# A change to a kernel

A Trainium2 kernel in raw Bass. Each change is traced through the code before it is run; then its result is given, and at the end why.

## The inputs

From the reference program:

~~~python
D_MODEL = 1024
BATCH = 1
SEQ = 512
DEPTH = 2
CHUNK = 64
N_MIXERS = 4
RMS_EPS = 1e-6
A_HEADS = 16
A_HEAD_DIM = D_MODEL // A_HEADS
A_WIDTH = A_HEADS * A_HEAD_DIM
A_LEFT_CHUNKS = 8
A_BAND = (A_LEFT_CHUNKS + 1) * CHUNK
A_MAX_REL = 256
A_REL_SIZE = (CHUNK - 1) + A_MAX_REL + 1
SG_FF = 6 * D_MODEL
SG_HALF = SG_FF // 2
SG_GROUPS = 8
SG_WINDOW = 128
GLA_HEADS = 4
GLA_KEY_WIDTH = D_MODEL // 2
GLA_VALUE_WIDTH = D_MODEL
GLA_DK = GLA_KEY_WIDTH // GLA_HEADS
GLA_DV = GLA_VALUE_WIDTH // GLA_HEADS
GLA_GATE_RANK = 16
GLA_TAU = 16.0
GLA_IN_WIDTH = 2 * GLA_KEY_WIDTH + 2 * GLA_VALUE_WIDTH + GLA_GATE_RANK
SB_HEADS = 16
SB_HEAD_DIM = D_MODEL // SB_HEADS
SB_WIDTH = SB_HEADS * SB_HEAD_DIM
SB_BLOCK = 128
FFN_HIDDEN = 4 * D_MODEL
DEPTH_2 = 1
ATTN_WIDTH = 512
N_HEADS = 8
HEAD_DIM = 64
N_KV_GROUPS = 2
HEADS_PER_GROUP = N_HEADS // N_KV_GROUPS
KV_WIDTH = N_KV_GROUPS * HEAD_DIM
CMP_LEN = 32
CMP_STRIDE = 16
CMP_HIDDEN = 256
SEL_BLOCK = 64
SEL_TOPN = 16
def setup_inputs(seed=0):
    out = dict(first_inputs(seed))
    for name, value in second_inputs(seed + 1).items():
        if name != "x":
            out[name + "_2"] = value
    return out
def setup_inputs(seed=0):
    import zlib
    import numpy as np
    out = dict(_drawn_inputs(seed))
    spreads = {}
    factors = {'norm_mix': 3.529,
     'a_q_gain': 8.0,
     'a_k_gain': 8.0,
     'a_rel_bias': 3.118,
     'b_v_gain': 6.637,
     'b_b_s': 5.618,
     'b_ada_2': 8.0,
     'norm_g_2': 8.0,
     'q_norm_g_2': 8.0,
     'k_cmp_norm_g_2': 21.679,
     'k_slc_norm_g_2': 8.0,
     'k_win_norm_g_2': 8.0,
     'cmp_pos_k_2': 8.0,
     'cmp_pos_v_2': 8.0,
     'cmp_w1_k_2': 6.278,
     'cmp_w2_k_2': 6.613,
     'ssm_a_re_2': 64.0,
     'ssm_a_im_2': 64.0,
     'ssm_log_dt_2': 64.0,
     'ssm_b_re_2': 64.0,
     'ssm_b_im_2': 64.0,
     'ssm_c_re_2': 64.0,
     'ssm_c_im_2': 64.0,
     'glu_w_2': 3.521,
     'glu_b_2': 200.0}
    for name, (base, spread) in spreads.items():
        noise = np.random.default_rng([zlib.crc32(name.encode()), seed]).standard_normal(out[name].shape)
        drawn = base * np.exp(spread * noise) if base else spread * noise
        out[name] = __import__('jax').numpy.asarray(drawn.astype(out[name].dtype))
    for name, factor in factors.items():
        out[name] = (out[name] * factor).astype(out[name].dtype)
    return out
~~~

## The kernel

This version passes the check below. Parts that the changes do not touch are left out, as marked.

~~~python
import concourse.bass as bass
from concourse import mybir
from concourse.alu_op_type import AluOpType as ALU
from contextlib import ExitStack
import math
F32 = mybir.dt.float32
F32R = mybir.dt.float32r
ACT = mybir.ActivationFunctionType
AX = mybir.AxisListType
P = 128
T = 512
D = 1024
KT = D // P
TT = T // P
SLAB = 2048
# ... lines 16 to 26 left out
S_FFN0 = S_AOUT + N_AOUT
S_BV = S_FFN0 + N_FFN
S_BUO = S_BV + N_BV
S_FFN1 = S_BUO + N_BUO
# ... lines 31 to 42 stand in the diff
ADA2_TILES = 24
N_ADA = 2 * ADA_TILES + ADA2_TILES
ADA_FIRST = 12
ADA_QKV = 16
A_HEADS, HD = 16, 64
SG_HALF, SG_GROUPS = 3072, 8
H_HEADS, H_GROUPS, N_BR = 8, 2, 3
CMP_N, CMP_PAD = 31, 32
G_ALL, CH, ST, L = 32, 16, 64, 8
NCH = T // L
GB = 8
# ... lines 54 to 56 left out
def program(nc, I, out):
    ctx = ExitStack()
    with ctx:
        sems = {}
        def sem(name):
            if name not in sems:
                sems[name] = ctx.enter_context(nc.semaphore(name))
            return sems[name]
        def sb(name, shape, dt=F32):
            return ctx.enter_context(nc.sbuf_tensor(name, shape, dt))
        ARENA = nc.sbuf_base + 31 & ~31
        placed = [0]
        def at(name, offset, shape, dt=F32):
# ... lines 70 to 72 left out
        def seq(name, shape, dt=F32):
# ... lines 74 to 79 left out
        h_hi = seq("h_hi", [P, KT, T], F32R)
        h_lo = seq("h_lo", [P, KT, T], F32R)
        w_raw = seq("w_raw", [P, 2, SLAB])
        w_hi = seq("w_hi", [P, SLAB], F32R), seq("w_hi1", [P, SLAB], F32R)
        w_lo = seq("w_lo", [P, SLAB], F32R), seq("w_lo1", [P, SLAB], F32R)
# ... lines 85 to 91 left out
        eps = seq("eps", [P, 1])
# ... lines 93 to 105 left out
        pre = at("pre", 18 * K, [P, KT, T])
# ... lines 107 to 112 left out
        a_v = at("a_v", 32 * K, [P, TT, D])
# ... lines 114 to 127 left out
        za = at("za", 0, [P, 4, T])
        zs = at("zs", 8 * K, [P, 4, T])
        uT = at("uT", 16 * K, [P, 4, T])
        hq = at("hq", 24 * K, [P, 4, T])
        hqr = at("hqr", 32 * K, [P, 4, T])
        hk = at("hk", 40 * K, [P, 2, T])
# ... lines 134 to 145 left out
        crT = at("crT", 72 * K, [P, 2, T])
        bl_hi = at("bl_hi", 76 * K, [P, 16, 2 * CMP_PAD], F32R)
        bl_lo = at("bl_lo", 80 * K, [P, 16, 2 * CMP_PAD], F32R)
        bl = at("bl", 84 * K, [P, 16, 2 * CMP_PAD])
# ... lines 150 to 164 left out
        posT = seq("posT", [P, 2, 32])
        w2c = seq("w2c", [P, 2, 2, HD])
        hdn = seq("hdn", [P, 2, 2, 2 * CMP_PAD])
# ... lines 168 to 170 left out
        kst = seq("kst", [CMP_PAD, 4])
# ... lines 172 to 181 left out
        U = at("U", 24 * K, [NCH, G_ALL, L * CH])
        UT = at("UT", 40 * K, [P, G_ALL, NCH])
# ... lines 184 to 213 left out
        ps = [ctx.enter_context(nc.psum_tensor(f"ps{b}", [P, 512], F32)) for b in range(8)]
        block = ctx.enter_context(nc.Block())
        class Count:
            def __init__(self):
                self.at, self.turn, self.reg = {}, {}, None
# ... lines 219 to 221 left out
            def add(self, name, n=1):
                self.at[name] = self.at.get(name, 0) + n
                return self(name)
            def base(self, name):
                return self.at.get(name, 0)
# ... lines 227 to 233 left out
                    self.at[name] = before.get(name, 0) + turns * turn.get(name, 0)
                self.reg, self.turn = None, {}
        def ps_of(c):
            return ps[c.base("bank") % 8]
# ... lines 238 to 247 stand in the diff
                sp.dma_start(tile[:], I[name]).then_inc(sem("consts_in"), 16)
            q = ADA_FIRST // 4
            for i in range(4):
                sp.dma_start(ada_first[:, q * i:q * (i + 1), :], I["ada"][q * i:q * (i + 1)].rearrange("k p d -> p k d"))\
                  .then_inc(sem(f"first_in{i}"), 16)
            for s in range(2):
                sp.dma_start(w_raw[:, s, :], I["slabs"][s]).then_inc(sem(f"raw_in{s}"), 16)
            with sp.Fori(1, N_SLABS // 2) as i:
                for s in range(2):
                    sp.wait_ge(sem("lo_done"), i * 2 + (s - 1))
                    sp.dma_start(w_raw[:, s, :], I["slabs"][i * 2 + s]).then_inc(sem(f"raw_in{s}"), 16)
# ... lines 259 to 263 left out
        def _(gp):
            for s in range(2):
                gp.dma_start(cond[:, s, :], I["c"][s:s + 1, :].to_broadcast([P, D])).then_inc(sem("c_in"), 16)
            gp.memset(ones[:], 1.0).then_inc(sem("ones_set"), 1)
            gp.memset(eps[:], EPS).then_inc(sem("ones_set"), 1)
            def ada(k0, k1):
                for k in range(k0, k1):
                    if k >= ADA_FIRST + 2:
# ... lines 272 to 278 stand in the diff
                        gp.wait_ge(sem("s_done"), TT * (h - 2))
                    gp.dma_start(a_bias[:, h % 3, :], I["a_bias"][h]).then_inc(sem(f"bias_in{h % 3}"), 16)
                if h >= 2:
                    ada(16 + ADA_QKV + h - 2, 16 + ADA_QKV + h - 1)
            with gp.Fori(0, ADA_TILES // 2) as i:
                for s in range(2):
                    gp.wait_ge(sem("ada_used"), i * 2 + (ADA_TILES + s - 1))
                    gp.dma_start(ada_raw[:, s, :], I["ada"][i * 2 + (ADA_TILES + s)]).then_inc(sem(f"ada_in{s}"), 16)
            gp.wait_ge(sem("slab_used"), S_BV)
            gp.dma_start(b_ws[:], I["b_ws"]).then_inc(sem("bws_in"), 16)
            gp.dma_start(b_bs[:], I["b_bs"][0:1].to_broadcast([P, SG_GROUPS, P])).then_inc(sem("bws_in"), 16)
            with gp.Fori(0, ADA2_TILES // 2) as i:
                for s in range(2):
                    gp.wait_ge(sem("ada_used"), i * 2 + (2 * ADA_TILES + s - 1))
                    gp.dma_start(ada_raw[:, s, :], I["ada"][i * 2 + (2 * ADA_TILES + s)]).then_inc(sem(f"ada_in{s}"), 16)
# ... lines 294 to 310 left out
        def _(pe):
# ... lines 312 to 318 left out
            def three(o, w, x, start, stop, weights_move=False):
                for n, (a, b) in enumerate(((0, 0), (0, 1), (1, 0))):
                    l, r = (x[a], w[b]) if weights_move else (w[a], x[b])
                    last = mm(o, l, r, start=start and n == 0, stop=stop and n == 2)
                return last
            def slab_t(x, nk=KT, tiles=2, ready=None, first=True, final=True, after=None, banks=None, n=T):
                s = c.base("slab") % 2
                wait(pe, "lo_done", c("slab", 1))
                for m in range(tiles):
                    b = banks[m] if banks else bank()
                    for k in range(nk):
                        if ready and m == 0:
                            pe.wait_ge(sem(ready[0]), c(ready[1], k + 1))
                        if x is H and c.reg is None:
                            h_ready(k)
                        cols = slice((k * tiles + m) * P, (k * tiles + m + 1) * P)
                        last = three(b[:, 0:n], (w_hi[s][:, cols], w_lo[s][:, cols]), (x[0](k), x[1](k)),
                                     first and k == 0, final and k == nk - 1)
                    last.then_inc(sem("slab_used" if m == tiles - 1 else "acc_full"), 1)
                    if after:
                        after(m)
                if ready:
                    c.add(ready[1], nk)
                c.add("slab")
# ... lines 343 to 358 left out
                            last.then_inc(sem("slab_used"), 1)
                        elif half:
                            last.then_inc(sem("acc_full"), 1)
                    c.add("slab")
            def sums(k):
# ... lines 364 to 367 left out
                for t in range(TT):
                    last = mm(norm_bank[0][:, t:t + 1], sq_x[:, k % 2, t * P:(t + 1) * P], ones[:, 0:1], start=k == 0 and t == 0,
# ... lines 370 to 372 left out
            def spread():
                pe.wait_ge(sem("ndiag"), TT * c("norm"))
                b = bank()
                for t in range(TT):
                    last = mm(b[:, t * P:(t + 1) * P], ones[:], diag[:, t, :], start=True, stop=True)
# ... lines 378 to 394 left out
            def transposes(src, signal, parts=P):
                b, col = bank(), 0
                for a in src:
                    w = a.shape[0]
                    last = nc.tensor.transpose(b[0:a.shape[-1], col:col + w], a, ident[0:w, 0:w])
                    col += w
                last.then_inc(sem(signal), 1)
            def attention(units, score, value, pre, extra=lambda s: None):
                U = len(units)
                for s in range(U + 4):
# ... lines 405 to 410 left out
                    if 0 <= u < U:
# ... lines 412 to 416 left out
                        for j in range(0, n, P):
                            w = min(P, n)
                            last = nc.tensor.transpose(b[0:w, j:j + P], pt[:, u % 4, j:j + w], ident[:])
                        last.then_inc(sem(pre + "t_full"), 1)
                    u = s - 4
                    if 0 <= u < U:
                        pe.wait_ge(sem(pre + "pt_ready"), u + 1)
                        if u >= 2:
                            pe.wait_ge(sem(pre + "o_done"), u - 1)
                        n = score(units[u])[2]
                        pt, nb = (a_pt if pre == "" else h_pt), max(1, n // P)
                        for j in range(nb):
                            w = min(P, n)
# ... lines 430 to 435 stand in the diff
                    slab_t(H)
                for s in range(4):
                    slab_t(hid, ready=("hid_lo_done", "hid") if s == 0 else None)
                for _ in c.loop(pe, QUARTERS - 2, turn):
                    for _ in range(4):
                        slab_t(H)
                    for s in range(4):
                        slab_t(hid, ready=("hid_lo_done", "hid") if s == 0 else None)
                for _ in range(4):
                    slab_t(H)
                down_and_sums(hid, ready=("hid_lo_done", "hid"))
# ... lines 447 to 457 left out
                        transposes([a_qn[:, p % 2, t, b * P:(b + 1) * P] for t in range(TT)], "xp_full")
            pe.wait_ge(sem("acc_free"), c("bank"))
            def score_a(u):
# ... lines 461 to 467 stand in the diff
            pe.wait_ge(sem("xo_lo"), KT)
            down_and_sums(H)
            ffn()
            for _ in range(6):
                panel_natural()
            pe.wait_ge(sem("bws_masked"), 1)
            for ch in range(CHUNKS):
                for s in range(4):
                    def mix(m):
# ... lines 477 to 480 left out
                        for t in range(TT):
                            last = mm(b[:, t * P:(t + 1) * P], b_v[:, t, gm * P:(gm + 1) * P], b_ws[:, gm // 3, :], start=True, stop=True)
                        last.then_inc(sem("mix_full"), 1)
# ... lines 484 to 493 left out
            b = bank()
            for t in range(TT):
                for k in range(KT):
# ... lines 497 to 504 stand in the diff
            for i in range(4):
                transposes([h_qr[:, t, i * P:(i + 1) * P] for t in range(TT)], "hx_full")
            pe.wait_ge(sem("hk_done"), 1)
            for i in range(2):
                transposes([h_kr[:, t, i * P:(i + 1) * P] for t in range(TT)], "hx_full")
            for kind in range(2):
                pe.wait_ge(sem("bl_done"), kind + 1)
                bs = [bank(), bank()]
# ... lines 513 to 518 stand in the diff
                for g in range(H_GROUPS):
                    for m in range(2):
                        col = (kind * 2 + g) * HD
# ... lines 522 to 527 stand in the diff
            def score_h(u):
                i, g, it, br = u
                r, ts = slice(HD * g, HD * g + HD), slice(it * P, (it + 1) * P)
                if br == 0:
                    return hq[r, i, ts], kcT[r, :], CMP_PAD
                return hqr[r, i, ts], hk[r, br - 1, 0:P * (it + 1)], P * (it + 1)
# ... lines 534 to 540 stand in the diff
            pe.wait_ge(sem("hx_done"), 4)
            for ct in range(4):
                for jj in range(2):
                    transposes([uT[:, ct, :].rearrange("p (n j) -> p j n", j=L)[:, 4 * jj + j, :] for j in range(4)], "u_full")
# ... lines 545 to 548 left out
            for blk in range(NBLK):
# ... lines 550 to 553 left out
                for q in range(2):
                    b = bank()
                    for g in range(4):
                        last = mm(b[0:CH, g * P:(g + 1) * P], bbo[:, 4 * q + g, :], Hc[:, 4 * q + g, 0:L * CH], start=True, stop=True)
                    last.then_inc(sem("kt_full"), 1)
                pe.wait_ge(sem("gt_done"), 2 * (blk + 1))
                for q in range(2):
                    b = bank()
                    for g in range(GB):
                        last = mm(b[:, g * NCH:(g + 1) * NCH], Gt[:, g, q * P:(q + 1) * P], UT[:, blk * GB + g, :], start=True, stop=True)
# ... lines 564 to 567 left out
                for g in range(GB):
# ... lines 569 to 571 left out
                    last = mm(o1, Hs[:, g, CH:], t_b[:, g, 0:NCH - 1], start=False, stop=True)
# ... lines 573 to 586 left out
        def _(act):
            c = Count()
            A = nc.scalar.activation
            def split():
                n = c.base("split")
                if c.reg is None and n >= N_SLABS:
                    return
                s = n % 2
                act.wait_ge(sem(f"raw_in{s}"), (c("split", -s) if c.reg is None else c("split", -s)) * 8 + 16)
                wait(act, "slab_used", c("split", -1))
                A(w_hi[s][:], w_raw[:, s, :], ACT.Copy).then_inc(sem("hi_done"), 1)
                c.add("split")
            def full(m, tiles=2):
                if m == tiles - 1:
                    act.wait_ge(sem("slab_used"), c("slab", 1))
                else:
                    act.wait_ge(sem("acc_full"), c.add("full"))
                b = ps_of(c)
                c.add("bank")
                return b
            def skip_t(tiles=2):
                split()
                c.add("full", tiles - 1)
                c.add("bank", tiles)
                c.add("slab")
            def natural(use):
                split()
                c.add("slab")
                split()
                for t in range(TT):
                    use(t, full(t, TT)) if use else (c.add("bank"), c.add("full", t < TT - 1))
                c.add("slab")
# ... lines 619 to 635 left out
            def norm(shift):
# ... lines 637 to 639 left out
                A(stat[:, 0:TT], b[:, 0:TT], ACT.Sqrt, bias=eps[:], scale=1.0 / D).then_inc(sem("nstd"), 1)
                c.add("bank", 2)
                for k in range(KT):
                    if k < KT - 1:
                        act.wait_ge(sem("npre"), (KT - 1) * (n - 1) + k + 1)
# ... lines 645 to 654 stand in the diff
                        w = min(P, n)
                        act.wait_ge(sem(pre + "t_full"), u + 1)
                        if u >= 3:
                            act.wait_ge(sem(pre + "o_full"), u - 2)
                        A(PT[0:w, u % 3, 0:max(P, n)], ps[3 + u % 2][0:w, 0:max(P, n)], ACT.Copy).then_inc(sem(pre + "pt_ready"), 1)
                    if s < U:
                        n = width(units[s])
                        act.wait_ge(sem(pre + "s_done"), s + 1)
                        if s >= 4:
                            act.wait_ge(sem(pre + "t_full"), s - 3)
                        if s >= 8:
                            act.wait_ge(sem(pre + "inv_done"), s - 7)
                        A(Pm[:, s % 4, 0:n], S[:, s % 3, 0:n], ACT.Exp, bias=neg_max[:, s % 8:s % 8 + 1], scale=-1.0,
                          accum_out=row_sum[:, s % 8:s % 8 + 1]).then_inc(sem(pre + "p_ready"), 1)
            def ffn():
                turn = dict(slab=8, split=8, bank=16, full=8)
                for part in range(3):
                    for _ in (c.loop(act, QUARTERS - 2, turn) if part == 1 else range(1)):
                        for s in range(4):
                            split()
                            for m in range(2):
                                g = 2 * s + m
                                b = full(m)
                                A(relu[:, g % 2, :], b[:], ACT.Relu).then_inc(sem("relu_done"), 1)
                                if g:
                                    high(g - 1, 1)
                            c.add("slab")
                        high(KT - 1, 0)
                        if part < 2:
                            for s in range(4):
                                skip_t()
                        else:
                            down_and_squares()
            def high(g, behind):
                act.wait_ge(sem("acc_free"), c("bank", -behind))
# ... lines 690 to 699 left out
            for kind, p in A_WALK:
                if kind == "p":
                    def square_a(t, b):
                        wait(act, "a_red", p)
                        A(a_sq[:, t, :], b[:], ACT.Square).then_inc(sem("a_sq_done"), 1)
                    natural(square_a)
                    act.wait_ge(sem("a_red"), p + 1)
                    A(rstd[:], stat[:], ACT.Sqrt, bias=eps[:], scale=1.0 / HD).then_inc(sem("a_std"), 1)
                elif kind == "v":
# ... lines 709 to 715 stand in the diff
                c.add("bank")
            down_and_squares()
            norm(24)
            ffn()
            norm(48)
            for p in range(6):
                natural(lambda t, b: A(b_v[:, t, p * 512:(p + 1) * 512], b[:], ACT.Gelu).then_inc(sem("bv_done"), 1))
            act.wait_ge(sem("v_red"), 1)
            A(stat[:, 0:TT], stat[:, 0:TT], ACT.Sqrt, bias=eps[:], scale=1.0 / SG_HALF).then_inc(sem("v_std"), 1)
# ... lines 725 to 732 left out
                        act.wait_ge(sem("acc_free"), c("bank"))
# ... lines 734 to 747 left out
            A(rstd[:], stat[:], ACT.Sqrt, bias=eps[:], scale=1.0 / HD).then_inc(sem("h_std"), 1)
# ... lines 749 to 751 left out
            natural(square_k)
            act.wait_ge(sem("h_red"), 2)
            A(rstd[:, 0:16], stat[:, 0:16], ACT.Sqrt, bias=eps[:], scale=1.0 / HD).then_inc(sem("h_std"), 1)
# ... lines 755 to 779 stand in the diff
                c.add("bank")
            A(par["dt"][:], par["dt"][:], ACT.Exp).then_inc(sem("dt_done"), 1)
            act.wait_ge(sem("ang_done"), 1)
            A(par["r1"][:], par["xr"][:], ACT.Exp).then_inc(sem("trig_done"), 1)
            A(par["r8"][:], par["xr"][:], ACT.Exp, scale=float(L)).then_inc(sem("trig_done"), 1)
            A(par["sn"][:], par["th"][:], ACT.Sin).then_inc(sem("trig_done"), 1)
            A(par["h2"][:], par["th"][:], ACT.Sin, scale=0.5).then_inc(sem("trig_done"), 1)
            act.wait_ge(sem("yn_done"), 8)
            A(ynat[:], ynat[:], ACT.Gelu_apprx_tanh).then_inc(sem("yn_gelu"), 1)
            c.add("bank", 8 + 4 + NBLK * 7 + 8)
            for ct in range(4):
                act.wait_ge(sem("yt_done"), ct + 1)
                A(y_hi[:, ct, :], yT[:, ct, :], ACT.Copy).then_inc(sem("y_hi_done"), 1)
# ... lines 793 to 797 left out
                    act.wait_ge(sem("acc_free"), c("bank", -2))
# ... lines 799 to 805 left out
        def _(dve):
            c = Count()
            V = nc.vector
            tt, ts_, stt, cp = V.tensor_tensor, V.tensor_scalar, V.scalar_tensor_tensor, V.tensor_copy
            def step(ins, *more):
                for i in (ins, *more):
                    i.then_inc(sem("dve_step"), 1)
                    c.add("step")
                dve.wait_ge(sem("dve_step"), c("step"))
            def split():
                n = c.base("split")
                if c.reg is None and n >= N_SLABS:
                    return
                s = n % 2
                dve.wait_ge(sem("hi_done"), c("split", 1))
                tt(w_lo[s][:], w_raw[:, s, :], w_hi[s][:].bitcast(F32), ALU.subtract).then_inc(sem("lo_done"), 1)
                c.add("split")
            def full(m, tiles=2):
                if m == tiles - 1:
                    dve.wait_ge(sem("slab_used"), c("slab", 1))
                else:
                    dve.wait_ge(sem("acc_full"), c.add("full"))
                b = ps_of(c)
                c.add("bank")
                return b
            def free(ins, n=1):
                ins.then_inc(sem("acc_free"), n)
            def freed():
                dve.wait_ge(sem("acc_free"), c("bank"))
            def ada(n, which):
                for _ in range(n):
                    o, s = c.base("ada") - ada_base[0], c.base("ada") % 2
                    first = c.reg is None and c.base("ada") < ADA_FIRST
                    if first:
                        dve.wait_ge(sem(f"first_in{c.base('ada') * 4 // ADA_FIRST}"), 16)
                    else:
                        dve.wait_ge(sem(f"ada_in{s}"), c("ada", -s - ADA_FIRST) * 8 + 16)
                    w = ada_first[:, c.base("ada"), :] if first else ada_raw[:, s, :]
                    V.tensor_tensor_reduce(out=w, in0=w, in1=cond[:, which, :], scale=1.0, scalar=0.0, op0=ALU.mult, op1=ALU.add,
                                           accum_out=mod_s[:, o:o + 1]).then_inc(sem("ada_used"), 1)
                    c.add("ada")
# ... lines 847 to 865 left out
            def natural(use):
                split()
                c.add("slab")
                split()
                for t in range(TT):
                    use(t, full(t, TT))
                c.add("slab")
            def norm(i, shift):
# ... lines 874 to 878 left out
                for t in range(TT):
                    ts_(diag[:, t, :], ident[:], rstd[:, t:t + 1], None, ALU.mult).then_inc(sem("ndiag"), 1)
# ... lines 881 to 883 left out
                for k in range(KT):
                    ins = stt(pre[:, k, :], xT[:, k, :], mod_a[:, k:k + 1], b[:], ALU.mult, ALU.mult)
                    if k < KT - 1:
                        ins.then_inc(sem("npre"), 1)
                    else:
                        free(ins)
                for k in range(KT):
# ... lines 891 to 897 stand in the diff
                    if s < U:
                        n = width(units[s])
                        dve.wait_ge(sem(pre + "s_full"), s + 1)
                        if s >= 3:
                            dve.wait_ge(sem(pre + "p_ready"), s - 2)
# ... lines 903 to 909 stand in the diff
                        V.reciprocal(row_inv[:, u % 8:u % 8 + 1], row_sum[:, u % 8:u % 8 + 1]).then_inc(sem(pre + "inv_done"), 1)
                        dve.wait_ge(sem(pre + "inv_done"), u + 1)
                        combine(u, units[u])
            def ffn(g, tiles, which):
                turn = dict(slab=8, split=8, bank=16, full=8, hid=KT, ada=tiles, mod=1)
                share = [(tiles * (s + 1)) // 8 - tiles * s // 8 for s in range(8)]
                for part in range(3):
                    ada_base[0] = c.base("ada")
                    for _ in (c.loop(dve, QUARTERS - 2, turn) if part == 1 else range(1)):
                        quarter(g, share, which, part == 2)
# ... lines 920 to 948 left out
            for kind, p in A_WALK:
                if kind == "p":
# ... lines 951 to 953 left out
                    V.tensor_reduce(stat[:], a_sq[:].rearrange("p t (h d) -> p (t h) d", d=HD), AX.X, ALU.add).then_inc(sem("a_red"), 1)
                    dve.wait_ge(sem("a_std"), p + 1)
                    step(V.reciprocal(stat[:], rstd[:]))
                    for t in range(TT):
                        free(tt(a_qn[:, p % 2, t, :].rearrange("p (h d) -> p h d", d=HD), banks[t][:].rearrange("p (h d) -> p h d", d=HD),
                                stat[:, 8 * t:8 * t + 8].unsqueeze(2).to_broadcast([P, 8, HD]), ALU.mult))
                    freed()
                    V.engine_nop().then_inc(sem("qn_done"), 1)
# ... lines 962 to 968 stand in the diff
                        o = (a_qT if p < 2 else a_kT)[:, 4 * (p % 2) + i, :]
                        free(ts_(o, ps_of(c)[:], aqk_g[:, p // 2:p // 2 + 1], HD ** -0.5 if p < 2 else 1.0, ALU.mult, ALU.mult))
                        c.add("bank")
            ada_put()
            def mask_a(u):
# ... lines 974 to 977 left out
            def combine_a(u, unit):
                h, it = unit
                dve.wait_ge(sem("o_full"), u + 1)
                ts_(a_o[:, it, h * HD:(h + 1) * HD], ps[5 + u % 2][:, 0:HD], row_inv[:, u % 8:u % 8 + 1], None, ALU.mult).then_inc(sem("o_done"), 1)
                if it == 1:
# ... lines 983 to 989 stand in the diff
                dve.wait_ge(sem("xo_lo"), i + 1)
                free(V.engine_nop())
                c.add("bank")
# ... lines 993 to 997 left out
            V.memset(b_ws[HD:P, :, 0:HD], 0.0).then_inc(sem("bws_masked"), 1)
# ... lines 999 to 1076 left out
            rope(h_kn, h_kr, 4, "hk_done")
            dve.wait_ge(sem("gates_full"), 1)
            b = ps_of(c)
            c.add("bank")
# ... lines 1081 to 1133 stand in the diff
            step(cp(kcn[:], b[0:CMP_PAD, 0:2 * HD].rearrange("n (g d) -> n g d", d=HD)),
                 cp(vc[:], b[0:CMP_PAD, 2 * HD:4 * HD].rearrange("n (g d) -> n g d", d=HD)))
            free(tt(kcsq[:], kcn[:], kcn[:], ALU.mult))
            freed()
            V.tensor_reduce(kst[:, 0:2], kcsq[:], AX.X, ALU.add).then_inc(sem("kc_red"), 1)
            dve.wait_ge(sem("kc_std"), 1)
# ... lines 1140 to 1145 stand in the diff
            dve.wait_ge(sem("gts_done"), 1)
            def mask_h(u):
                i, g, it, br = u
                return h_cmask[:, it, :] if br == 0 else h_mask[:, P * (TT - 1 - it):T]
            def combine_h(u, unit):
# ... lines 1151 to 1156 left out
                o, p_ = h_o[:, it, hp * HD:(hp + 1) * HD], ps[5 + u % 2][:, 0:HD]
                if br == 0:
                    ins = ts_(o, p_, w, None, ALU.mult)
                else:
# ... lines 1161 to 1167 stand in the diff
                dve.wait_ge(sem("hxo_full"), i + 1)
                tt(h_pt[:, i % 2, :], ps_of(c)[:], za[:, i, :], ALU.mult).then_inc(sem("hxo_gated"), 1)
                dve.wait_ge(sem("hxo_hi"), i + 1)
                tt(h_lo[:, i, :], h_pt[:, i % 2, :], h_hi[:, i, :].bitcast(F32), ALU.subtract).then_inc(sem("hx_done"), 1)
# ... lines 1172 to 1215 left out
            for q in range(8):
                dve.wait_ge(sem("u_full"), q + 1)
                ct, jj = q // 2, q % 2
                src = ps_of(c)[0:NCH, :].rearrange("n (j g c) -> n j g c", j=4, g=8)
                for j in range(4):
                    ins = cp(U[:, 8 * ct:8 * ct + 8, (4 * jj + j) * CH:(4 * jj + j + 1) * CH], src[:, j, :, :])
# ... lines 1222 to 1316 left out
            for q in range(8):
# ... lines 1318 to 1320 left out
                for g in range(4):
                    ins = cp(dst[:, 4 * q + g, :, :], src[:, g, :, :])
# ... lines 1323 to 1359 left out
def kernel(**inputs):
# ... lines 1361 to 1365 left out
    def natural(w):
        K, N = w.shape
        return w.reshape(K // 512, 4, 128, N // 512, 512).transpose(3, 0, 2, 1, 4).reshape(-1, 128, SLAB)
    def transposed(w):
        K, N = w.shape
        return w.reshape(8, 128, N // 256, 256).transpose(2, 1, 0, 3).reshape(-1, 128, SLAB)
    def down(w, parts):
        return [transposed(x) for x in np.split(w, parts, axis=0)]
    def ffn(l):
        up = np.split(transposed(a["ffn_w1"][l]), QUARTERS)
        return [x for pair in zip(up, down(a["ffn_w2"][l], QUARTERS)) for x in pair]
# ... lines 1377 to 1381 left out
    cols = np.cumsum([0, 512] + [128] * 6 + [512, 24, 512, 512])
    q, kcr, vcr, ksl, vsl, kwn, vwn, z_a, g_br, u, z_s = (w[:, cols[i]:cols[i + 1]] for i in range(11))
    heads = lambda m, n: m.reshape(m.shape[0], 8, n)[:, order].reshape(m.shape[0], 8 * n)
# ... lines 1385 to 1395 stand in the diff
    A = {"slabs": slabs, "ada": np.concatenate([ada(a["ada_w"][0]), ada(a["ada_w"][1]), ada(a["w_ada_2"][0])]),
         "xT": a["x"][0].T.reshape(KT, 128, T).transpose(1, 0, 2), "ident": np.eye(128),
         "norm_g": np.stack([col(a["norm_mix"][0]), col(a["norm_ffn"][0]), col(a["norm_mix"][1]), col(a["norm_ffn"][1]),
                             col(a["norm_g_2"][0])], 1),
         "mod_b": np.concatenate([col(a["ada_b"][0]), col(a["ada_b"][1]), col(a["b_ada_2"][0])], 1),
         "aqk_g": np.stack([np.tile(a["a_q_gain"][0], 2), np.tile(a["a_k_gain"][0], 2)], 1),
         "bv_g": col(a["b_v_gain"][0]), "c": np.concatenate([a["c"], a["c_2"]])}
    p, y = np.arange(128)[:, None], np.arange(T)[None, :]
    bias = a["a_rel_bias"][0][:, np.clip(p - y + 384, -63, 256) + 63]
# ... lines 1405 to 1409 left out
    tiles = lambda m: m.reshape(TT, 128, -1).transpose(1, 0, 2)
# ... lines 1411 to 1419 left out
    ks, kw = a["k_slc_norm_g_2"][0], a["k_win_norm_g_2"][0]
# ... lines 1421 to 1423 left out
    A["posT"] = np.tile(np.stack([a["cmp_pos_k_2"][0].T, a["cmp_pos_v_2"][0].T], 1), (2, 1, 1))
    A["w2c"] = np.stack([a[f"cmp_w2_{x}_2"][0].reshape(2, 128, 64).transpose(1, 0, 2) for x in "kv"], 1)
    A["glu_b"] = col(a["glu_b_2"][0])
    half = np.repeat([-1.0, 1.0], 64)
# ... lines 1428 to 1439 left out
    arrays, I = {}, {}
# ... lines 1441 to 1443 left out
        I[name] = nc.dram_tensor(f"in_{name}", v.shape, F32, kind="ExternalInput").ap()
# ... lines 1445 to 1449 left out
~~~

## The check

Each version is built for the chip and then run in the instruction-level simulator with its race detector on. The run must end, and the outputs must be finite and agree with the reference within bounds. A version can fail by a data race, a semaphore race, a deadlock, NaN or inf, wrong values, a read of memory that it has not written, or a refusal by the build. The simulator fills memory that was never written with NaN and refuses most reads of bytes that still belong to an earlier tile.

## Change 1, to the kernel above

~~~diff
--- before.py
+++ after.py
@@ -31,12 +31,10 @@
 S_HQ = S_FFN1 + N_FFN
 S_HKV = S_HQ + 2
 S_HCR = S_HKV + 2
-S_HZA = S_HCR + 1
-S_HZS = S_HZA + 2
-S_HU = S_HZS + 2
-S_HCK = S_HU + 2
-S_HCV = S_HCK + 2
-S_HGLU = S_HCV + 2
+S_HCK = S_HCR + 2
+S_HCV = S_HCK + 3
+S_HU = S_HCV + 4
+S_HGLU = S_HU + 2
 S_HOUT = S_HGLU + 1
 N_SLABS = S_HOUT + 4
 ADA_TILES = 48
@@ -238,10 +236,22 @@
         def wait(eng, name, value):
             if not isinstance(value, int) or value > 0:
                 eng.wait_ge(sem(name), value)
-        A_WALK = [("p", 0), ("p", 1), ("x", 0), ("p", 2), ("x", 1), ("p", 3), ("x", 2), ("v", 0), ("x", 3), ("v", 1)]
+        A_WALK = [("p", 0), ("p", 1), ("x", 0), ("p", 2), ("x", 1), ("p", 3), ("x", 2), ("v", 0), ("x", 3)]
         UNITS_A = [(h, it) for h in range(A_HEADS) for it in range(TT)]
         UNITS_H = [(i, g, it, br) for i in range(4) for g in range(H_GROUPS) for it in range(TT) for br in range(N_BR)]
         NUA, NUH = len(UNITS_A), len(UNITS_H)
+        class Side:
+            def __init__(self, per, uses):
+                self.per, self.uses, self.steps = per, uses, -(-KT // per) + 1
+            def tiles(self, s):
+                u, r = divmod(s, self.steps)
+                return (u, range(r * self.per, min(KT, (r + 1) * self.per))) if u < 2 * self.uses else (0, ())
+            def copy(self, s):
+                u, r = divmod(s, self.steps)
+                return u if r == self.steps - 1 and u < 2 * self.uses else None
+            def slab(self, s):
+                return s % (self.uses * self.steps) == 0 and s < 2 * self.uses * self.steps
+        SIDE_A, SIDE_H = Side(3, TT), Side(2, 2)
         @block.sync
         def _(sp):
             for name, tile in (("xT", xT), ("ident", ident), ("norm_g", norm_g), ("mod_b", mod_b), ("aqk_g", aqk_g), ("bv_g", bv_g)):
@@ -272,7 +282,7 @@
                         gp.wait_ge(sem("ada_used"), k - 1)
                     gp.dma_start(ada_raw[:, k % 2, :], I["ada"][k]).then_inc(sem(f"ada_in{k % 2}"), 16)
             ada(ADA_FIRST, 16 + ADA_QKV)
-            gp.wait_ge(sem("acc_free"), 40)
+            gp.wait_ge(sem("acc_free"), 2 + 4 * len(A_WALK))
             for h in range(A_HEADS + 2):
                 if h < A_HEADS:
                     if h >= 3:
@@ -430,6 +440,21 @@
                             last = mm(ps[5 + u % 2][:, 0:HD], pt[0:w, u % 3, j * P:(j + 1) * P], value(units[u], j), start=j == 0, stop=j == nb - 1)
                         last.then_inc(sem(pre + "o_full"), 1)
                     extra(s)
+            def side(plan, s, pair, base=[0]):
+                u, ks = plan.tiles(s)
+                sl = c.base("slab") % 2
+                if plan.slab(s):
+                    wait(pe, "lo_done", c("slab", 1))
+                for k in ks:
+                    if k == 0:
+                        wait(pe, "side_free", base[0])
+                        base[0] += 1
+                    o, w, x, move = pair(u, k, sl)
+                    last = three(o, w, x, k == 0, k == KT - 1, weights_move=move)
+                    if k == KT - 1:
+                        last.then_inc(sem("slab_used" if u % plan.uses == plan.uses - 1 else "acc_full"), 1)
+                        if u % plan.uses == plan.uses - 1:
+                            c.add("slab")
             def ffn(norm_next=True):
                 turn, hid = dict(slab=8, bank=16, hid=KT), tile_of(hid_hi, hid_lo)
                 for _ in range(4):
@@ -461,7 +486,15 @@
                 h, it = u
                 r = slice(HD * (h % 2), HD * (h % 2) + HD)
                 return a_qT[r, h // 2, it * P:(it + 1) * P], a_kT[r, h // 2, 0:P * (it + 1)], P * (it + 1)
-            attention(UNITS_A, score_a, lambda u, j: a_v[:, j, u[0] * HD:(u[0] + 1) * HD], "")
+            def value_a(u, j):
+                if u == (8, 0):
+                    pe.wait_ge(sem("side_free"), 2 * TT)
+                return a_v[:, j, u[0] * HD:(u[0] + 1) * HD]
+            def pair_a(u, k, sl):
+                t, cols = u % TT, slice(k * 256, (k + 1) * 256)
+                return (ps[7][:, 0:256], (w_hi[sl][:, cols], w_lo[sl][:, cols]),
+                        (h_hi[:, k, t * P:(t + 1) * P], h_lo[:, k, t * P:(t + 1) * P]), True)
+            attention(UNITS_A, score_a, value_a, "", lambda s: side(SIDE_A, s, pair_a))
             pe.wait_ge(sem("o_done"), NUA)
             for i in range(KT):
                 transposes([a_o[:, t, i * P:(i + 1) * P] for t in range(TT)], "xo_full")
@@ -497,8 +530,8 @@
                     last = three(b[:, t * 24:(t + 1) * 24], (wg_hi[:, k, :], wg_lo[:, k, :]),
                                  (h_hi[:, k, t * P:(t + 1) * P], h_lo[:, k, t * P:(t + 1) * P]), k == 0, k == KT - 1, weights_move=True)
             last.then_inc(sem("gates_full"), 1)
-            for _ in range(7):
-                slab_t(H)
+            slab_t(H)
+            slab_t(H)
             pe.wait_ge(sem("hq_done"), 1)
             for i in range(4):
                 transposes([h_qn[:, t, i * P:(i + 1) * P] for t in range(TT)], "hx_full")
@@ -513,6 +546,7 @@
                 for s in range(2):
                     x = (lambda k, s=s: bl_hi[:, 8 * s + k, :]), (lambda k, s=s: bl_lo[:, 8 * s + k, :])
                     slab_t(x, banks=bs, first=s == 0, final=s == 1, n=2 * CMP_PAD)
+                slab_t(H)
             pe.wait_ge(sem("hdn_done"), 2)
             b = bank()
             for kind in range(2):
@@ -522,6 +556,7 @@
                         last = mm(b[0:CMP_PAD, col:col + HD], hdn[:, kind, m, g * CMP_PAD:(g + 1) * CMP_PAD], w2c[:, kind, m, :],
                                   start=m == 0, stop=m == 1)
             last.then_inc(sem("kc_full"), 1)
+            slab_t(H)
             pe.wait_ge(sem("kcn_done"), 1)
             transposes([kcn[:].rearrange("n g d -> n (g d)")], "kct_full")
             pe.wait_ge(sem("acc_free"), c("bank"))
@@ -534,7 +569,10 @@
             def value_h(u, j):
                 i, g, it, br = u
                 return vc[:, g, :] if br == 0 else hv[:, j, (br - 1) * P + g * HD:(br - 1) * P + (g + 1) * HD]
-            attention(UNITS_H, score_h, value_h, "h")
+            def pair_h(u, k, sl):
+                cols = slice((2 * k + u % 2) * P, (2 * k + u % 2 + 1) * P)
+                return ps[7][:], (w_hi[sl][:, cols], w_lo[sl][:, cols]), (h_hi[:, k, :], h_lo[:, k, :]), False
+            attention(UNITS_H, score_h, value_h, "h", lambda s: side(SIDE_H, s, pair_h))
             pe.wait_ge(sem("ho_done"), NUH)
             for i in range(4):
                 transposes([h_o[:, t, i * P:(i + 1) * P] for t in range(TT)], "hxo_full")
@@ -645,10 +683,23 @@
                     else:
                         act.wait_ge(sem("acc_free"), c("bank"))
                     A(h_hi[:, k, :], pre[:, k, :], ACT.Identity, bias=mod[:, shift + k:shift + k + 1]).then_inc(sem("nhi"), 1)
-            def attention(units, width, pre):
+            def side(plan, s, place, base=[0]):
+                if plan.slab(s):
+                    split()
+                u = plan.copy(s)
+                if u is not None:
+                    if u % plan.uses == plan.uses - 1:
+                        c.add("slab")
+                        act.wait_ge(sem("slab_used"), c("slab"))
+                    else:
+                        act.wait_ge(sem("acc_full"), c.add("full"))
+                    o = place(u)
+                    A(o, ps[7][:, 0:o.shape[-1]], ACT.Copy).then_inc(sem("side_free"), 1)
+            def attention(units, width, pre, plan, place):
                 U = len(units)
                 S, Pm, PT = (a_s, a_p, a_pt) if pre == "" else (h_s, h_p, h_pt)
                 for s in range(U + 3):
+                    side(plan, s, place)
                     u = s - 3
                     if 0 <= u < U:
                         n = width(units[u])
@@ -709,7 +760,8 @@
                     natural(None)
                 else:
                     c.add("bank", 4)
-            attention(UNITS_A, lambda u: P * (u[1] + 1), "")
+            attention(UNITS_A, lambda u: P * (u[1] + 1), "", SIDE_A,
+                      lambda u: a_v[:, u % TT, 512 + 256 * (u // TT):768 + 256 * (u // TT)])
             for i in range(KT):
                 act.wait_ge(sem("xo_full"), i + 1)
                 A(h_hi[:, i, :], ps_of(c)[:], ACT.Copy).then_inc(sem("xo_hi"), 1)
@@ -755,25 +807,27 @@
             c.add("bank")
             act.wait_ge(sem("gates_copied"), 1)
             A(h_gts[:], h_gts[:], ACT.Sigmoid).then_inc(sem("gts_done"), 1)
-            for _ in range(7):
-                skip_t()
-            act.wait_ge(sem("z_copied"), 1)
-            A(za[:], za[:], ACT.Silu).then_inc(sem("z_done"), 1)
-            A(zs[:], zs[:], ACT.Silu).then_inc(sem("z_done"), 1)
+            skip_t()
+            skip_t()
             c.add("bank", 10)
             for kind in range(2):
-                split()
-                c.add("slab")
-                split()
-                c.add("slab")
+                for _ in range(2):
+                    split()
+                    c.add("slab")
                 c.add("full", 2)
                 c.add("bank", 2)
                 act.wait_ge(sem("hdn_copied"), kind + 1)
                 A(hdn[:, kind, :, :], hdn[:, kind, :, :], ACT.Gelu_apprx_tanh).then_inc(sem("hdn_done"), 1)
+                skip_t()
             act.wait_ge(sem("kc_red"), 1)
             A(kst[:, 0:2], kst[:, 0:2], ACT.Sqrt, bias=eps[0:CMP_PAD, :], scale=1.0 / HD).then_inc(sem("kc_std"), 1)
+            skip_t()
             c.add("bank", 2)
-            attention(UNITS_H, lambda u: CMP_PAD if u[3] == 0 else P * (u[2] + 1), "h")
+            act.wait_ge(sem("z_copied"), 1)
+            A(za[:], za[:], ACT.Silu).then_inc(sem("z_done"), 1)
+            A(zs[:], zs[:], ACT.Silu).then_inc(sem("z_done"), 1)
+            attention(UNITS_H, lambda u: CMP_PAD if u[3] == 0 else P * (u[2] + 1), "h", SIDE_H,
+                      lambda u: uT[:, u, :])
             for i in range(4):
                 act.wait_ge(sem("hxo_gated"), i + 1)
                 A(h_hi[:, i, :], h_pt[:, i % 2, :], ACT.Copy).then_inc(sem("hxo_hi"), 1)
@@ -891,7 +945,7 @@
                     dve.wait_ge(sem("nhi"), KT * (n - 1) + k + 1)
                     stt(h_lo[:, k, :], pre[:, k, :], mod[:, shift + k:shift + k + 1], h_hi[:, k, :].bitcast(F32), ALU.add, ALU.subtract)\
                         .then_inc(sem("nlo"), 1)
-            def attention(units, width, mask, combine, pre, extra=lambda s: None):
+            def attention(units, width, mask, combine, pre, plan):
                 U = len(units)
                 S = a_s if pre == "" else h_s
                 for s in range(U + 4):
@@ -903,7 +957,8 @@
                         V.tensor_tensor_reduce(out=S[:, s % 3, 0:n], in0=ps[s % 3][:, 0:n], in1=mask(units[s]), scale=-1.0,
                                                scalar=3e38, op0=ALU.add, op1=ALU.min, accum_out=neg_max[:, s % 8:s % 8 + 1])\
                          .then_inc(sem(pre + "s_done"), 1)
-                    extra(s)
+                    if plan.slab(s):
+                        split()
                     u = s - 4
                     if 0 <= u < U:
                         dve.wait_ge(sem(pre + "p_ready"), u + 1)
@@ -962,7 +1017,7 @@
                     ada(3, 0)
                 elif kind == "v":
                     natural(lambda t, b: free(cp(a_v[:, t, p * 512:(p + 1) * 512], b[:])))
-                    ada(2, 0)
+                    ada(4, 0)
                 else:
                     for i in range(4):
                         dve.wait_ge(sem("xp_full"), 4 * p + i + 1)
@@ -983,7 +1038,9 @@
                     ada(1, 0)
                 if it == TT - 1 and h % 8 == 7:
                     ada_put()
-            attention(UNITS_A, lambda u: P * (u[1] + 1), mask_a, combine_a, "")
+            attention(UNITS_A, lambda u: P * (u[1] + 1), mask_a, combine_a, "", SIDE_A)
+            c.add("slab", 2)
+            c.add("full", 2 * (TT - 1))
             for i in range(KT):
                 dve.wait_ge(sem("xo_hi"), i + 1)
                 tt(h_lo[:, i, :], ps_of(c)[:], h_hi[:, i, :].bitcast(F32), ALU.subtract).then_inc(sem("xo_lo"), 1)
@@ -1081,53 +1138,60 @@
             step(cp(h_gts[:], b[:, 0:TT * 24].rearrange("p (t n) -> p t n", n=24)))
             V.engine_nop().then_inc(sem("gates_copied"), 1)
             free(V.engine_nop())
-            for tile, tiles in ((crT, 2), (za, 4), (zs, 4), (uT, 4)):
-                for s in range(tiles // 2):
-                    split()
-                    for m in range(2):
-                        b = full(m)
-                        free(cp(tile[:, 2 * s + m, :], b[:]))
-                    c.add("slab")
-                if tile is zs:
-                    freed()
-                    V.engine_nop().then_inc(sem("z_copied"), 1)
-            freed()
-            for i in range(8):
-                dve.wait_ge(sem("hx_full"), i + 1)
-                free(ts_((hq if i < 4 else hqr)[:, i % 4, :], ps_of(c)[:], HD ** -0.5, None, ALU.mult))
-                c.add("bank")
-            for i in range(2):
-                dve.wait_ge(sem("hx_full"), 9 + i)
-                free(cp(hk[:, i, :], ps_of(c)[:]))
-                c.add("bank")
-            step(V.memset(bl[:], 0.0))
-            for kind in range(2):
+            def half(tile, k):
+                split()
+                for m in range(2):
+                    b = full(m)
+                    free(cp(tile[:, 2 * k + m, :], b[:]))
+                c.add("slab")
+            def blocks(kind):
                 ins = []
                 src = crT[:, kind, :].rearrange("p (n l) -> p l n", l=16)
                 for lp in range(2):
                     for g in range(H_GROUPS):
                         r = slice(HD * g, HD * g + HD)
-                        for half in range(2):
-                            ins.append(tt(bl[HD * lp:HD * lp + HD, 8 * half:8 * half + 8, CMP_PAD * g:CMP_PAD * g + CMP_N],
-                                          src[r, :, half:half + CMP_N].rearrange("p (a b) n -> p a b n", b=2)[:, :, lp, :],
-                                          posT[r, kind, 16 * half:16 * half + 16].rearrange("p (a b) -> p a b", b=2)[:, :, lp].unsqueeze(2)
+                        for half_ in range(2):
+                            ins.append(tt(bl[HD * lp:HD * lp + HD, 8 * half_:8 * half_ + 8, CMP_PAD * g:CMP_PAD * g + CMP_N],
+                                          src[r, :, half_:half_ + CMP_N].rearrange("p (a b) n -> p a b n", b=2)[:, :, lp, :],
+                                          posT[r, kind, 16 * half_:16 * half_ + 16].rearrange("p (a b) -> p a b", b=2)[:, :, lp].unsqueeze(2)
                                           .to_broadcast([HD, 8, CMP_N]), ALU.add))
                 step(*ins)
-                if kind:
-                    dve.wait_ge(sem("slab_used"), S_HCK + 2)
+            def split_blocks(kind):
                 step(cp(bl_hi[:], bl[:]))
                 tt(bl_lo[:], bl[:], bl_hi[:].bitcast(F32), ALU.subtract).then_inc(sem("bl_done"), 1)
                 dve.wait_ge(sem("bl_done"), kind + 1)
+            half(crT, 0)
+            freed()
+            step(V.memset(bl[:], 0.0))
+            blocks(0)
+            split_blocks(0)
+            half(za, 0)
+            for i in range(8):
+                dve.wait_ge(sem("hx_full"), i + 1)
+                free(ts_((hq if i < 4 else hqr)[:, i % 4, :], ps_of(c)[:], HD ** -0.5, None, ALU.mult))
+                c.add("bank")
+            for i in range(2):
+                dve.wait_ge(sem("hx_full"), 9 + i)
+                free(cp(hk[:, i, :], ps_of(c)[:]))
+                c.add("bank")
+            for kind in range(2):
                 split()
                 c.add("slab")
+                c.add("full", 1)
+                if kind == 0:
+                    blocks(1)
                 split()
-                c.add("full", 1)
                 for m in range(2):
                     b = full(m)
                     free(cp(hdn[:, kind, m, :], b[:, 0:2 * CMP_PAD]))
                 freed()
                 V.engine_nop().then_inc(sem("hdn_copied"), 1)
                 c.add("slab")
+                if kind == 0:
+                    split_blocks(1)
+                    half(za, 1)
+                else:
+                    half(zs, 0)
             dve.wait_ge(sem("kc_full"), 1)
             b = ps_of(c)
             c.add("bank")
@@ -1140,6 +1204,9 @@
             step(V.reciprocal(kst[:, 2:4], kst[:, 0:2]))
             step(tt(kcn[:], kcn[:], kst[:, 2:4].unsqueeze(2).to_broadcast([CMP_PAD, 2, HD]), ALU.mult))
             tt(kcn[:], kcn[:], kcg_b[:].unsqueeze(1).to_broadcast([CMP_PAD, 2, HD]), ALU.mult).then_inc(sem("kcn_done"), 1)
+            half(zs, 1)
+            freed()
+            V.engine_nop().then_inc(sem("z_copied"), 1)
             dve.wait_ge(sem("kct_full"), 1)
             free(cp(kcT[:], ps_of(c)[:, 0:CMP_PAD]))
             c.add("bank")
@@ -1161,7 +1228,9 @@
                     dve.wait_ge(sem("ho_done"), u)
                     ins = stt(o, p_, w, o, ALU.mult, ALU.add)
                 ins.then_inc(sem("ho_done"), 1)
-            attention(UNITS_H, lambda u: CMP_PAD if u[3] == 0 else P * (u[2] + 1), mask_h, combine_h, "h")
+            attention(UNITS_H, lambda u: CMP_PAD if u[3] == 0 else P * (u[2] + 1), mask_h, combine_h, "h", SIDE_H)
+            c.add("slab", 2)
+            c.add("full", 2)
             dve.wait_ge(sem("z_done"), 2)
             dve.wait_ge(sem("ho_done"), NUH)
             for i in range(4):
@@ -1385,11 +1454,13 @@
     w_out = a["w_out_2"][0]
     w_out = np.concatenate([w_out[:512].reshape(8, 64, D)[order].reshape(512, D), w_out[512:]])
     glu = a["glu_w_2"][0].reshape(4, 128, 512).transpose(1, 0, 2).reshape(1, 128, SLAB)
-    slabs = np.concatenate([natural(a["a_w_in"][0]), transposed(a["a_w_out"][0])] + ffn(0)
+    a_in = a["a_w_in"][0]
+    za = transposed(heads(z_a, 64))
+    slabs = np.concatenate([natural(a_in[:, :2560]), transposed(a_in[:, 2560:]), transposed(a["a_w_out"][0])] + ffn(0)
                            + [natural(b_in[:, SG_HALF:])] + b_slabs + ffn(1)
                            + [natural(heads(q, 64)), natural(np.concatenate([ksl, kwn, vsl, vwn], 1)),
-                              transposed(np.concatenate([kcr, vcr], 1)), transposed(heads(z_a, 64)), transposed(z_s), transposed(u)]
-                           + down(a["cmp_w1_k_2"][0], 2) + down(a["cmp_w1_v_2"][0], 2) + [glu, transposed(w_out)])
+                              transposed(np.concatenate([kcr, vcr], 1)), za[:1]] + down(a["cmp_w1_k_2"][0], 2) + [za[1:]]
+                           + down(a["cmp_w1_v_2"][0], 2) + [transposed(z_s), transposed(u), glu, transposed(w_out)])
     assert slabs.shape == (N_SLABS, 128, SLAB), slabs.shape
     col = lambda v: v.reshape(-1, 128).T
     ada = lambda m: m.T.reshape(-1, 128, D)
~~~

### Trace

1. Hunks in order.
 - Slab constants reordered around S_HCR.
 - A_WALK loses `("v", 1)`; class Side, SIDE_A, SIDE_H added.
 - The gp wait on acc_free becomes `2 + 4 * len(A_WALK)`.
 - PE gains `side` (bank ps[7], lo_done, side_free, acc_full, slab_used), `value_a`, `pair_a` and `pair_h`. Seven slab_t(H) become 2 + 1 + 1 + 1, with two slabs moved into attention.
 - ACT gains `side` (split, copy out of ps[7], side_free). Its skip_t calls and Silu move.
 - DVE attention calls split by plan, ada(2) becomes ada(4), and crT/bl/za/zs are reordered through `half`, `blocks` and `split_blocks`.
 - Host packing of a_w_in, za, zs and u is reordered.

2. Slab order. From S_HCR the old count is 1+2+2+2+2+2 = 11; the new one is 2+3+4+2 = 11, so N_SLABS holds. PE order is crT, za0, ck0, ck1, za1, cv0, cv1, zs0, zs1, u0, u1. The host gives kcr/vcr, `za[:1]`, k down 2, `za[1:]`, v down 2, z_s 2, u 2. These match. For a_w_in, 2560 columns natural give 10 slabs and 512 transposed give 2, so 12 as before.

3. Operand layout. `transposed` on [1024, 512] gives a slab of 128 × (8 × 256), and `pair_a` takes `k * 256:(k + 1) * 256` as the moving operand with h[:, k, 128 tokens] stationary. The output is 128 tokens × 256 columns in ps[7][:, 0:256]. ACT stores it at `512 + 256 * (u // TT)`: 512..767 for u 0..3, 768..1023 for u 4..7. `pair_h` takes `(2 * k + u % 2) * P`, the same as slab_t's `(k * tiles + m) * P`, and lands in uT[:, u]. Both outputs fit one 2 KiB bank, and a Copy from PSUM to SBUF is legal on ACT.

4. Side by hand. SIDE_A: per 3, steps 3+1 = 4, 8 units, 32 trips. s=0: k 0..2; s=1: 3..5; s=2: 6,7; s=3: range(9, 8) is empty and copy gives u=0. Last: s=31, copy u=7. Slabs at s=0 and 16. SIDE_H: steps 5, slabs at 0 and 10, last copy at s=19, with range(8, 8) empty at the copy step.

5. Does ps[7] collide? Attention uses ps[0..2], ps[3..4] and ps[5..6], so 7 is unused by it. Earlier readers are covered by `pe.wait_ge(sem("acc_free"), c("bank"))` before both attentions. Unit u waits side_free >= base[0], which is u in A and 8+u in H because the default list persists. Each first matmul has start=True at k=0 and this group alone uses the bank, so its has_written bits are not cleared midway; the Trainium skill's PSUM page says such a clear would be silent.

6. Semaphore counts. In A, per four units PE raises acc_full 3 times and slab_used once. ACT's copy takes `c.add("full")` three times, then adds slab and waits slab_used at 11, later 12. DVE adds slab 2 and full 2·3 = 6. In H, one acc_full per slab makes full 2 and slab 2 on DVE. All agree. No bank is added on any engine for side work, so the bank numbering stays common.

7. Split buffers. At s=0 split n=10 uses slot 0; PE's base slab 10 % 2 = 0. ACT's split waits slab_used >= 9; at s=16, n=11 waits 10, already reached. DVE's split waits hi_done 11, then raises lo_done, which PE awaits at the end of trip 0. No overwrite of a slot in use.

8. Can trips deadlock? ACT at s=3 waits acc_full from the end of PE trip 2. PE by then needs p_ready only of earlier units and DVE's s_done for earlier trips; pt_ready for u=s-4 comes from ACT trip s-1. The next k=0, PE trip 4, needs side_free 1 from ACT trip 3. Middle: PE trip 16 needs side_free 4 from ACT trip 15, which needs PE trip 14. DVE's combine at trip s needs PE's output of u=s-4, issued before `extra(s)`. `value_a` at trip 36 waits for side_free 8, given at ACT trip 31. Some score waits lie in left-out lines 405 to 410, but nothing printed forms a cycle. H has the same lag: ACT trip 4 waits PE trip 3.

9. Are a_v columns read too soon? Heads 8..15 read columns 512 up; units run in head order, the first is (8, 0), and its wait of 2·TT = 8 covers all copies. Columns below 512 come from panel v0, freed before attention. h_hi/h_lo are overwritten only after xo_full or hxo_full, which follow the side matmuls in PE order, and MATMULs complete in order.

10. acc_free for a_bias. With norm's 2 banks, 9 entries × 4 give 38, and PE itself waits for that total; the value is met, and is the full set. Ada tiles: 4·3 + 4 = 16, as the old 4·3 + 2·2.

11. H prologue, DVE against PE. Banks on PE: crT 2, za0 2, ten transposes, bs 2, za1 2, cv 2, zs0 2, kc 1, zs1 2, kct 1. DVE consumes in that order. ACT adds 4, 10, (2+2) twice, zs1 2 and 2: 4+10+8+2+2 = 26; PE's sum is 26. ACT's waits: hdn_copied comes before its za1 `skip_t`, and DVE raises hdn_copied before `half(za, 1)`; kc_red comes before the zs1 `skip_t`, while PE raises kc_full before that slab. No cycle.

12. The block tiles. `freed()` after `half(crT, 0)` orders the crT reads in `blocks(0)`, and memset is stepped. The removed `S_HCK + 2` wait protected bl_hi; now `full(1)` of ck1 waits slab_used at exactly S_HCK+2 before `split_blocks(1)`. `blocks(1)` rewrites only bl, whose last reader was awaited through bl_done. Does the earlier memset hit live data? bl_hi, bl_lo and bl cover 76K to 88K. The places of h_qn, h_qr and h_kr, still to be transposed, are in left-out lines; hk ends at 44K and crT starts at 72K, but the printed lines do not settle it. The load of posT is unseen too, though its tile is a `seq` one.

13. uT's new writer. Its PE reader waits `hx_done` 4; DVE raises that after `hxo_hi`, which ACT raises after its side copies. The last ps[7] read at ACT trip 19 precedes pt_ready values that PE awaits before reusing the bank. z_done still gates za on DVE. The uT and a_v spans were reserved through attention before the change as well.

14. Names: `half` on DVE replaces a loop variable, renamed half_; no printed line uses S_HZA or S_HZS. Unprinted gp waits on slab constants cannot be judged.

15. Weighing: no printed line yields a fault. The riskiest new access is ps[7] shared by PE and ACT inside attention, closed by `wait(pe, "side_free", base[0])` with the acc_free wait before it; next is the early bl write, left partly to unseen placements. The forecast is a pass, with the remaining doubt on a race in those placements.

Verdict before the run: it passes the check (chance of passing: 77 in 100).

### Result

The version passed the check.

## Why change 1 passed

A near version failed with a data race:

~~~text
PsumBankConflict: PSUM bank conflict (core 0): DVE READ(ps5) and the earlier PE WRITE(ps5) both use PSUM bank 5, partitions 0-31, and nothing orders them: the earlier instruction is PE instruction #6912 and engine DVE is only synchronized with PE instructions through #6892.
Prior Instruction I-7645 :  PE Matmult out=[dt.float32@ps5_set:[[512, 128], [1, 64]]] in=[dt.float32r@bl_lo_120_set+896:[[1024, 128], [1, 64]], dt.float32r@w_hi1_54_set+1536:[[2048, 128], [1, 128]]] start_tensor_calc=False stop_tensor_calc=False tile_size=(128, 128) tile_position=(0, 0) 
[cut]
~~~

From that version to this one:

~~~diff
--- before.py
+++ after.py
@@ -815,5 +815,5 @@
                     split()
                     c.add("slab")
-                c.add("full", 1)
+                c.add("full", 2)
                 c.add("bank", 2)
                 act.wait_ge(sem("hdn_copied"), kind + 1)
@@ -1178,4 +1178,5 @@
                 split()
                 c.add("slab")
+                c.add("full", 1)
                 if kind == 0:
                     blocks(1)
~~~

The prologue could most easily have broken in its count of `acc_full`. Each compression kind runs two `slab_t` calls into the same `bs`. Each call raises `acc_full` once, at m = 0, and `slab_used` once, so a kind adds two. DVE waits only for the second call's signal. It therefore needs `c.add("full", 1)` plus the one added in `full(0)`, total two; ACT needs `c.add("full", 2)`.

The near version lacked DVE's line. For the first kind `full(0)` then waited one too low, and the first slab's signal met it while the second slab was still accumulating. The message fits: the PE matmul has both start and stop False. Its offsets are bl_lo+896 = row 14 = 8 + 6 and w_hi1+1536 = column block 12 = 2·6 + 0, so s = 1, k = 6, m = 0. The buffer names the first kind: slabs are loaded in pairs, so N_SLABS = S_HCR + 16 is even, and ck1 (S_HCR + 3) sits in `w_hi1` while cv1 (S_HCR + 6) sits in `w_hi`.

ACT was short by one per kind, two by attention, so its `side` wait on `acc_full` would have let it copy `ps[7]` early (not run).

The counting rule comes from the code. The bank conflict is the checker's message, and the PSUM page agrees.

The trace in hindsight. No step's conclusion proved false here, but step 7's split numbers look one too low. The message has DVE synchronized through #6892, which is 20 before a matmul at place 19 of ck1 (counting from 0), so it is ck0's last; a split that runs one slab ahead would explain that, and the guard `n >= N_SLABS` points the same way, though the lines that would start it are not printed. Steps 5 and 6 came nearest to deciding it: 8 side_free in A, 8+u in H, `full` 6 and 2, all recount. The gap is step 11. It recounts banks (26 on PE and on ACT) and wait order, but never counts `acc_full` against `c.add("full", …)` in the two-slab kinds, where the near version fell. Steps 6 and 13 lean on that uncounted base for ACT's H waits. Steps 8, 12 and 14 left doubts over lines not printed: score waits, the places of h_qn, h_qr and h_kr, and the gp waits on slab constants. The pass settles these for the checker, not for a chip.

To carry over. When slab consumption is reordered and several slabs accumulate into one bank, count every increment of the shared semaphore on the producer against each consumer's local counter, including signals a consumer skips without waiting.
